# A change to a kernel

A Trainium2 kernel in raw Bass. Each change is traced through the code before it is run; then its result is given, and at the end why.

## The inputs

From the reference program:

~~~python
D_MODEL = 1024
BATCH = 1
SEQ = 256
DEPTH = 2
D_FF = 2816
NORM_EPS = 1e-6
N_BRANCH = 3
RW_HEADS = 8
RW_HEAD_DIM = 64
RW_WIDTH = RW_HEADS * RW_HEAD_DIM
RW_DECAY_RANK = 64
RW_ICL_RANK = 64
RW_VRES_RANK = 32
RW_GATE_RANK = 128
RW_GN_EPS = 64e-5
CV_CHANNELS = 512
CONV_TAPS = 31
CV_LN_EPS = 1e-5
MLA_HEADS = 8
MLA_Q_RANK = 384
MLA_KV_RANK = 256
MLA_NOPE = 64
MLA_ROPE = 32
MLA_QK = MLA_NOPE + MLA_ROPE
MLA_V = 64
ROPE_THETA = 10000.0
Q_BLOCK = 128
RW_COLS = 3 * RW_WIDTH + 2 * RW_DECAY_RANK + 2 * RW_ICL_RANK + RW_GATE_RANK
CV_COLS = 2 * CV_CHANNELS
MLA_COLS = MLA_Q_RANK + MLA_KV_RANK + MLA_ROPE
GATE_COLS = N_BRANCH * D_MODEL
N_IN = RW_COLS + CV_COLS + MLA_COLS + GATE_COLS
kernel_name = 'hybrid_rwkv7_conformer_mla_encoder'
~~~

The reference program's inputs, by name, type and shape:

~~~text
x: float32 [1, 256, 1024]
positions: int32 [1, 256]
norm_ffn1: float32 [2, 1024]
ffn1_w1: float32 [2, 1024, 2816]
ffn1_w3: float32 [2, 1024, 2816]
ffn1_w2: float32 [2, 2816, 1024]
norm_mix: float32 [2, 1024]
w_in: float32 [2, 1024, 6688]
rw_mu: float32 [2, 1920]
rw_w0: float32 [2, 2, 512]
rw_w_up: float32 [2, 2, 64, 512]
rw_a0: float32 [2, 2, 512]
rw_a_up: float32 [2, 2, 64, 512]
rw_g_up: float32 [2, 128, 512]
rw_k_k: float32 [2, 512]
rw_k_a: float32 [2, 512]
rw_r_k: float32 [2, 8, 64]
rw_v0: float32 [1, 512]
rw_v_down: float32 [1, 1024, 32]
rw_v_up: float32 [1, 32, 512]
rw_gn_g: float32 [2, 512]
rw_gn_b: float32 [2, 512]
rw_w_branch: float32 [2, 512, 1024]
cv_dw_w: float32 [2, 31, 512]
cv_dw_b: float32 [2, 512]
cv_ln_g: float32 [2, 512]
cv_ln_b: float32 [2, 512]
cv_w_branch: float32 [2, 512, 1024]
mla_q_norm: float32 [2, 384]
mla_w_uq: float32 [2, 384, 768]
mla_kv_norm: float32 [2, 256]
mla_w_ukv: float32 [2, 256, 1024]
mla_qk_q_g: float32 [2, 96]
mla_qk_k_g: float32 [2, 96]
mla_w_branch: float32 [2, 512, 1024]
w_o: float32 [2, 1024, 1024]
norm_ffn2: float32 [2, 1024]
ffn2_w1: float32 [2, 1024, 2816]
ffn2_w3: float32 [2, 1024, 2816]
ffn2_w2: float32 [2, 2816, 1024]
~~~

## The kernel

This version passes the check below. Parts that the changes do not touch are left out, as marked.

~~~python
import numpy as np
from contextlib import ExitStack
import concourse.bass as bass
import concourse.mybir as mybir
F = mybir.dt.float32
R = mybir.dt.float32r
BF = mybir.dt.bfloat16
ALU = mybir.AluOpType
ACT = mybir.ActivationFunctionType
AX = mybir.AxisListType
P = 128
D = 1024
S = 256
DEPTH = 2
FF = 2816
KC = D // P
NFF = FF // P
NT = S // P
# ... lines 19 to 22 left out
RW = H * HD
RC = RW // P
# ... lines 25 to 33 left out
LEVELS = 6
# ... lines 35 to 45 left out
RAW, HL = 3, 3
# ... lines 47 to 53 left out
BRANCH_ORDER = (2, 1, 0)
# ... lines 55 to 82 left out
def constants():
# ... lines 84 to 115 left out
    lev = np.zeros((P, 2, LEVELS - 1, C))
    for n in range(LEVELS):
# ... lines 118 to 125 left out
    sc = np.ones((P, 2, S))
# ... lines 127 to 135 left out
PIECES = KC
PAIRS = RC
FILL_A = {"latent squares": 12, "latents normed": 24, "squares": 20, "inverse": 10, "turned": 12, "scored": 20}
for _p in range(PAIRS):
# ... lines 140 to 151 stand in the diff
        self.pieces, self.done = 0, 0
    def at(self, point, lag=0):
        assert self.points.pop(0) == point, point
        self.pieces += self.plan[point]
        while self.done < self.pieces // self.unit - lag:
            next(self.work)
            self.done += 1
# ... lines 159 to 163 left out
class Steps:
# ... lines 165 to 167 left out
    def mark(self, key):
        self.n += 1
        assert key not in self.now, key
        self.now[key] = self.n
        return self.sem, 1
    def at(self, key):
        if self.known is None:
            return self.sem, 1
        total, values = self.known[self.name]
        return self.sem, self.layer * total + values[key]
    def counted(self):
        return self.n, self.now
def program(nc, x, pos, stream, vecs, cst_in, msk_in, lora, wuq_in, wukv_in, out, known):
    ctx = ExitStack()
    with ctx:
# ... lines 183 to 199 left out
        gs = sb("gs", [P, 2, S])
# ... lines 201 to 213 left out
        banks = ctx.enter_context(nc.psum_tensor("banks", [P, 8, 512], F))
        bank = [banks[:, i, :] for i in range(8)]
# ... lines 216 to 230 left out
        merged = view(4 * Q1, KC, S)
# ... lines 232 to 269 left out
        kr = view(M0 + 4 * Q1, RC, NT, 2, P)
# ... lines 271 to 273 left out
        tk = view(M0 + 8 * Q1, 3, NT, RW)
# ... lines 275 to 289 left out
        def cc(name, n, at=0, rows=P):
# ... lines 291 to 308 left out
        tile_used = sem("tile_used")
# ... lines 310 to 319 left out
        vec = Steps(sem("vector_step"), "vec", known)
        act = Steps(sem("scalar_step"), "act", known)
        ten = Steps(sem("tensor_step"), "ten", known)
        poo = Steps(sem("pool_step"), "poo", known)
# ... lines 324 to 349 left out
                sp.wait_ge(vec.sem, 1 if known is None else (DEPTH - 1) * known["vec"][0] +
                           known["vec"][1][("residual", 1, m)])
# ... lines 352 to 354 left out
        def _(pool):
# ... lines 356 to 358 left out
            def first_norm(base):
                for c in range(1, KC - 1):
# ... lines 361 to 364 left out
                    nc.gpsimd.tensor_tensor(fsq[:, 0, :], fsq[:, 0, :], fsq[:, c, :], ALU.add).then_inc(first_sums, 1)
            def norm(i):
                for c in range(1, KC - 1):
                    pool.wait_ge(*act.at(("squares", i, c)))
                    if c > 1:
                        pool.wait_ge(*poo.at(("sums", i, c - 1)))
                    settled(pool)
                    nc.gpsimd.tensor_tensor(fsq[:, 0, :], fsq[:, 0, :], fsq[:, c, :], ALU.add)\
                        .then_inc(*poo.mark(("sums", i, c)))
# ... lines 374 to 376 left out
            pool.wait_ge(*vec.at(("g lo", 0, 2)))
# ... lines 378 to 385 left out
            for c in range(KC):
                nc.gpsimd.tensor_tensor(fsq[:, c, :], xT[:, c, :], rstd[:, 1, :], ALU.mult)\
                    .then_inc(*poo.mark(("x normed", c)))
            pool.wait_ge(*vec.at(("h lo", KC - 1)))
            settled(pool)
            nc.gpsimd.memset(upad[:, :, 0:HALF], 0.0).then_inc(*poo.mark("pad left"))
            nc.gpsimd.memset(upad[:, :, HALF + S:], 0.0).then_inc(*poo.mark("pad right"))
            pool.wait_ge(*act.at("cv mean"))
            settled(pool)
            for c in range(RC):
                nc.gpsimd.tensor_tensor(cvo[:, c, :], cvo[:, c, :], cv_st[:, 0, :], ALU.subtract)\
                    .then_inc(*poo.mark(("cv centred", c)))
            pool.wait_ge(*vec.at("cv inverse"))
            pool.wait_ge(*act.at("cv squares"))
            pool.wait_ge(*poo.at(("cv centred", RC - 1)))
            settled(pool)
            for c in range(RC):
                nc.gpsimd.tensor_tensor(cvo[:, c, :], cvo[:, c, :], cv_st[:, 1, :], ALU.mult)\
                    .then_inc(*poo.mark(("cv normed", c)))
            for c in range(RC):
                pool.wait_ge(*act.at(("cv weighted", c)))
                settled(pool)
                nc.gpsimd.tensor_tensor(cvo[:, c, :], cvo[:, c, :], cv_sq[:, c, :], ALU.mult)\
                    .then_inc(*poo.mark(("cv act", c)))
            for c in range(RC):
                pool.wait_ge(*act.at(("u hi", 1, c)))
                pool.wait_ge(*poo.at(("cv act", c)))
                settled(pool)
                nc.gpsimd.tensor_tensor(c_lo[:, c, :], cvo[:, c, :], c_hi[:, c, :].bitcast(F), ALU.subtract)\
                    .then_inc(*poo.mark(("u", 1, c)))
            norm(2)
            pool.wait_ge(*vec.at(("hx lo", 2, KC - 1)))
# ... lines 418 to 426 left out
        def _(pe):
# ... lines 428 to 454 left out
            def norm(i):
# ... lines 456 to 459 left out
                else:
                    pe.wait_ge(*act.at(("squares", i, KC - 1)))
                    pe.wait_ge(*poo.at(("sums", i, KC - 2)))
# ... lines 463 to 465 left out
            def ffn(f, tile0):
# ... lines 467 to 478 left out
                for b in range(KC * NFF):
# ... lines 480 to 483 left out
                    if m == 0:
                        pe.wait_ge(*vec.at(("g lo", f, j)))
# ... lines 486 to 496 left out
            first_tiles(lambda k: vec.at(("hx lo", 1, k)), hx_hi, hx_lo,
# ... lines 498 to 502 left out
            def tile_pieces(n, o):
                pe.wait_ge(lo_ready, L * TILES + n + 1 + RAW)
                for k in range(KC):
                    if n == T_CV:
                        pe.wait_ge(*vec.at(("h lo", k)))
# ... lines 508 to 511 left out
                    yield
            def fill_a():
                for n in range(T_CV, T_BR):
                    if n < T_RW:
# ... lines 516 to 518 left out
                        yield from tile_pieces(n, bank[6 + c % 2][:, e * S:(e + 1) * S])
                    else:
                        i = n - T_RW
                        if i < 2:
                            pe.wait_ge(*vec.at(("glu", RC - 2 + i)))
                        else:
                            pe.wait_ge(*act.at(("column", n - 2)))
# ... lines 526 to 534 stand in the diff
                        if late:
                            pe.wait_ge(*vec.at(("merge", BRANCH_ORDER[back // KC], back % KC)))
                            yield from tile_pieces(gates + e, bank[bank0 + (c + e) % nb][:, S:2 * S])
                    pe.wait_ge(lo_ready, L * TILES + y + 1 + RAW)
                    for e in range(2):
# ... lines 540 to 548 stand in the diff
                            if e == 1 and k == RC - 1:
                                last.then_inc(tile_used, 1)
                            yield
                    if not late:
                        for e in range(2):
                            yield from tile_pieces(gates + e, bank[bank0 + (c + e) % nb][:, S:2 * S])
            def fill_r():
                pe.wait_ge(*act.at(("column", T_VD - 1)))
# ... lines 557 to 563 stand in the diff
            fa.at("latent squares")
            pe.wait_ge(*act.at("latent squares"))
            for a, b, o in ((0, QC, 0), (QC, QC + KVC, S)):
                for c in range(a, b):
                    m = TE.matmul(bank[0][:, o:o + S], cc("ones", P), sq_lat[:, c, :], start=c == a, stop=c == b - 1)
            m.then_inc(*ten.mark("latent norms"))
            fa.at("latents normed")
# ... lines 571 to 592 left out
            m.then_inc(*ten.mark("k turned"))
# ... lines 594 to 610 left out
            m.then_inc(*ten.mark("sums"))
# ... lines 612 to 634 left out
            m.then_inc(*ten.mark("q turned"))
# ... lines 636 to 710 left out
            for d in range(2):
                if d == 0:
# ... lines 713 to 716 left out
                    m.then_inc(*ten.mark("key sums"))
# ... lines 718 to 737 left out
                    pe.wait_ge(*vec.at("values"))
# ... lines 739 to 744 left out
                pe.wait_ge(*vec.at(("kr kk", d)))
# ... lines 746 to 753 left out
                for i in range(3):
                    if i:
                        pe.wait_ge(*vec.at(("bt" if i == 1 else "kt", d)))
                    for t in range(NT):
# ... lines 758 to 761 left out
                        m.then_inc(*ten.mark(("tk", d, q)))
                fr.at(("tk", d))
                pe.wait_ge(*act.at(("tk", d, 5)))
                pe.wait_ge(*vec.at(("kr", d)))
                for q in QUADS:
# ... lines 767 to 769 left out
                    order = [(*m, t, e) for t in range(NT) for i in range(2) for m in members(q)[i::2]
                             for e in range(2)]
                    for x, h, r, j, t, e in order:
# ... lines 773 to 775 left out
                    for x, h, r, j, t, e in order:
# ... lines 777 to 779 left out
                    m.then_inc(*ten.mark(("pairs", d, q)))
                    for x, h, r, j, t, e in order:
# ... lines 782 to 786 left out
                    m.then_inc(*ten.mark(("turned pairs", d, q)))
                    fr.at(("pairs", d, q))
                both = [(x, t, i, slice(HD * i, HD * i + HD), slice(HD - HD * i, P - HD * i))
                        for x in range(4) for t in range(NT) for i in range(2)]
                for lv in range(1, LEVELS):
                    for q in QUADS:
                        pe.wait_ge(*vec.at(("g2", d, 1) if lv == 1 and q == 0 else ("mn", d, q, lv - 1)))
                        settled(pe)
                        for x, t, i, e, f in both:
# ... lines 796 to 801 stand in the diff
                        for x, t, i, e, f in both:
                            o = slice((x * NT + t) * C, (x * NT + t + 1) * C)
                            if lv < LEVELS - 1:
                                TE.matmul(bank[3 * q + 1 + i][e, o], mn[f, i, 4 * q + x, t, :], zz[f, 4 * q + x, t, :],
# ... lines 806 to 808 left out
                        m.then_inc(*ten.mark(("mz", d, q, lv)))
# ... lines 810 to 816 left out
                for q in QUADS:
                    pe.wait_ge(*vec.at(("mn", d, q, LEVELS - 1)))
                    settled(pe)
                    for x, h, _, _ in members(q):
                        for t in range(NT):
                            for i, (e, f) in enumerate(halves):
                                m = TE.matmul(bank[3 * q + 1][e, (x % 4 * NT + t) * C:(x % 4 * NT + t + 1) * C],
                                              mn[f, i, x, t, :], tk[f, 0, t, h * HD:(h + 1) * HD],
# ... lines 825 to 867 left out
                if d == 0:
                    pe.wait_ge(*act.at(("sw", 1)))
                    lora(1, 1, (2, 5))
                    pe.wait_ge(*vec.at(("conv", *CONV_TAPS[-1][::-1])))
# ... lines 872 to 907 left out
            m.then_inc(*ten.mark("gn mean"))
# ... lines 909 to 916 left out
            pe.wait_ge(*act.at("gn squares"))
            for j in range(RC):
                m = TE.matmul(bank[0][0:H, 0:S], cc("es", H, j * SUMS), tB[:, j, :], start=j == 0, stop=j == RC - 1)
            m.then_inc(*ten.mark("gn sums"))
            fr.at("gn sums")
            pe.wait_ge(*vec.at("gn inverse"))
# ... lines 923 to 926 left out
            m.then_inc(*ten.mark("gn spread"))
            for _ in branch_pieces(2, 0, 4, 4, u_hi, u_lo):
                pass
            pe.wait_ge(*vec.at(("merge", 0, KC - 3)))
            first_tiles(lambda k: vec.at(("m lo", k)), m_hi, m_lo,
                        [(L * TILES + T_WO + e, (T_WO + e) % HL, bank[4 + e][:, 0:S], True) for e in range(2)])
            for c in range(2, KC):
                pe.wait_ge(*vec.at(("x mixed", c - 4) if c >= 4 else ("merge", 0, KC - 4 + c)))
# ... lines 935 to 943 left out
        def _(sc):
            SE = nc.scalar
            def hi(L, m):
                sc.wait_ge(raw_in[m % RAW], (L * (TILES // RAW) + (m // RAW + 1)) * 16)
                sc.wait_ge(tile_used, L * TILES + (m + 1))
                SE.copy(whi[:, m % HL, :], raw[:, m % RAW, :]).then_inc(hi_ready, 1)
# ... lines 950 to 959 left out
            def used(n):
                sc.wait_ge(tile_used, L * TILES + n + 1 + HL)
            def chunk(i, c):
# ... lines 963 to 968 left out
                sc.wait_ge(*vec.at(("residual", 0, c) if i == 1 else ("x mixed", c)))
                SE.mul(hx_hi[:, c, :], xT[:, c, :], vv("norm_mix" if i == 1 else "norm_ffn2", c))\
                    .then_inc(*act.mark(("hx hi", i, c)))
# ... lines 972 to 978 left out
            def ffn(f, tile0):
                def sig(j):
                    sc.wait_ge(*vec.at(("ab", f, j)))
                    SE.activation(g_s[:, j % 2, :], ab[:, j % 3, 0, :], ACT.Sigmoid).then_inc(*act.mark(("sig", f, j)))
                def g_round(j):
                    sc.wait_ge(*vec.at(("glu", f, j)))
                    SE.copy(gg[:, j, 0, :], g_f[:, j % 2, :]).then_inc(*act.mark(("g hi", f, j)))
# ... lines 986 to 997 left out
                for n in range(NFF):
# ... lines 999 to 1001 left out
                    if f == 0 and n == ROPE_AT + 11:
# ... lines 1003 to 1006 left out
                        SE.preload_act_table(ACT.Sigmoid)
            def h_round(c):
                sc.wait_ge(*poo.at(("x normed", c)))
                SE.mul(h_hi[:, c, :], fsq[:, c, :], vv("norm_mix", c)).then_inc(*act.mark(("h hi", c)))
            ffn(0, T_FFN1)
            hi(L, T_MLA + HL)
            root(1)
            hi(L, T_MLA + 1 + HL)
            hi(L, T_MLA + 2 + HL)
            for a, b in ((0, 2), (2, 5), (5, KC)):
                for c in range(a, b):
                    h_round(c)
                hi(L, T_MLA + (3 if a == 0 else 4 if a == 2 else 5) + HL)
            def fill_a():
                for n in range(T_CV, T_BR):
                    src = bank[6 + (n - T_RW) % 2]
                    used(n)
                    if n < T_RW:
                        if (n - T_CV) % 2:
# ... lines 1026 to 1028 left out
                            SE.activation(gs[:, c % 2, :], bank[6 + c % 2][:, S:2 * S], ACT.Sigmoid)\
                                .then_inc(*act.mark(("column", n)))
                    elif n < T_VD:
                        i = n - T_RW
                        sc.wait_ge(*(vec.at(("mixed", i - 4) if i >= 4 else "pp edges")))
                        SE.copy(pp[:, i % 4, 1:S + 1], src[:, 0:S])
                        SE.mul(pt[:, i % 4, :], src[:, 0:S], mus[:, 0, i:i + 1]).then_inc(*act.mark(("column", n)))
                    else:
                        sc.wait_ge(*vec.at(("mixed", N_RW - 1)))
                        SE.copy(wag[0:32, 3, :], src[0:32, 0:S]).then_inc(*act.mark(("column", n)))
                    hi(L, n + HL)
                    yield
            def branch_tiles(order, b, bank0, nb):
# ... lines 1042 to 1047 stand in the diff
                    yield
                    for e in range(2):
                        back = KC * order + c + e - 2
                        if back >= 0:
                            sc.wait_ge(*vec.at(("merge", BRANCH_ORDER[back // KC], back % KC)))
                        else:
                            sc.wait_ge(*vec.at(("glu", RC + back)))
                        used(n + 2 if order == 2 else n + 1 + e)
                        SE.activation(gs[:, e, :], bank[bank0 + (c + e) % nb][:, S:2 * S], ACT.Sigmoid)\
                            .then_inc(*act.mark(("gate", b, c + e)))
                        if order < 2 or e == 1:
                            hi(L, n + 1 + e + HL)
                        if order == 2 and c + e >= 2:
                            m_round(c + e - 2)
                        yield
            def m_round(c):
                sc.wait_ge(*vec.at(("merge", 0, c)))
                SE.copy(m_hi[:, c, :], merged[:, c, :]).then_inc(*act.mark(("m hi", c)))
            def fill_r():
                yield from branch_tiles(0, 2, 6, 2)
                yield from branch_tiles(1, 1, 6, 2)
            fa = Filling(FILL_A, fill_a(), PIECES)
            fr = Filling(FILL_R, fill_r(), PIECES)
# ... lines 1071 to 1074 left out
            fa.at("latent squares")
# ... lines 1076 to 1079 left out
            fa.at("latents normed")
            pairs = lambda b: bank[b].rearrange("p (j t) -> p j t", j=2)
            for g in range(2):
                sc.wait_ge(*ten.at(("k", g)))
                SE.copy(kn[:, 2 * g:2 * g + 2, :], pairs(2 + g)).then_inc(*act.mark(("k", g)))
# ... lines 1085 to 1087 left out
            SE.copy(qr, pairs(0)).then_inc(*act.mark("q rotary"))
            sc.wait_ge(*act.at("q rotary"))
            SE.activation(qr_sq, qr, ACT.Square)
            for g in range(2):
                sc.wait_ge(*ten.at(("q", g)))
                SE.copy(qn[:, 2 * g:2 * g + 2, :], pairs(4 + g)).then_inc(*act.mark(("q", g)))
# ... lines 1094 to 1099 left out
            fa.at("squares")
            sc.wait_ge(*ten.at("sums"))
# ... lines 1102 to 1104 left out
            fa.at("inverse")
            fa.at("turned")
# ... lines 1107 to 1113 left out
                    SE.activation(prob[p % 2][:, e, t, :], bank[e][:, t * S:(t + 1) * S], ACT.Exp,
                                  bias=mx[:, p % 2, i:i + 1], scale=SCALE, accum_out=mx[:, p % 2, 4 + i:5 + i])\
                        .then_inc(*act.mark(("exp", p, i)))
            def u_round(j):
# ... lines 1118 to 1142 stand in the diff
            SE.preload_act_table(ACT.Sqrt)
            sc.wait_ge(*ten.at("key sums"))
            SE.activation(rn_rw[0:H, 0, :], bank[4][0:H, 0:S], ACT.Sqrt).then_inc(*act.mark("key rms"))
            SE.preload_act_table(ACT.Sigmoid)
            fr.at("key sums")
            def sw(d, two_banks):
                sc.wait_ge(*ten.at(("lora", d, 0)))
                for c in range(RC):
                    m = SE.activation(tA[:, c, :], bank[two_banks[c // 2]][:, (c % 2) * S:(c % 2 + 1) * S], ACT.Sigmoid,
                                      bias=vv("w0", d * RC + c))
                m.then_inc(*act.mark(("sw", d)))
            def icl(d, two_banks):
                sc.wait_ge(*ten.at(("lora", d, 1)))
                for c in range(RC):
                    m = SE.activation(tB[:, c, :], bank[two_banks[c // 2]][:, (c % 2) * S:(c % 2 + 1) * S], ACT.Sigmoid,
# ... lines 1158 to 1171 left out
            for d in range(2):
                if d == 0:
# ... lines 1174 to 1177 left out
                    for c in range(RC):
                        m = SE.activation(nu[:, c, :], bank[4 + c // 2][:, (c % 2) * S:(c % 2 + 1) * S], ACT.Sigmoid,
                                          bias=vv("v0", c))
                    m.then_inc(*act.mark("nu"))
                    SE.activation(wag[:, 2, :], wag[:, 2, :], ACT.Sigmoid).then_inc(*act.mark("wag gate"))
                    fr.at("nu")
                if d == 0:
                    exps_of(0)
                    ends(0)
                    SE.preload_act_table(ACT.Sigmoid)
                if d == 0:
                    fr.at("values")
# ... lines 1190 to 1193 left out
                fr.at(("kr", d))
                for q in range(6):
                    sc.wait_ge(*ten.at(("tk", d, q)))
                    SE.copy(tk[:, q // NT, q % NT, :], bank[q][:, :]).then_inc(*act.mark(("tk", d, q)))
                fr.at(("tk", d))
                if d:
                    for c in range(RC):
                        sc.wait_ge(*poo.at(("cv normed", c)))
                        SE.activation(cv_sq[:, c, :], cvo[:, c, :], ACT.Sigmoid, bias=vv("ln_b", c), scale=vv("ln_g", c))\
# ... lines 1203 to 1207 left out
                                              scale=vv("ln_g", i)).then_inc(*act.mark(("cv weighted", i)))
                if d:
                    for c in range(RC):
                        sc.wait_ge(*poo.at(("cv act", c)))
# ... lines 1212 to 1217 stand in the diff
                    SE.copy(slots(gv, q), bank[3 * q]).then_inc(*act.mark(("gv", d, q)))
                for q in QUADS:
                    sc.wait_ge(*ten.at(("x", d, q)))
                    SE.copy(slots(xs, q), bank[3 * q + 1]).then_inc(*act.mark(("x", d, q)))
# ... lines 1222 to 1235 left out
                if d == 0:
                    sc.wait_ge(*poo.at(("cv centred", RC - 1)))
                    SE.activation(cv_sq, cvo, ACT.Square).then_inc(*act.mark("cv squares"))
                fr.at(("state", d, 2))
                if d == 0:
# ... lines 1241 to 1245 left out
                    SE.preload_act_table(ACT.Sigmoid)
            fr.at("sums over")
            sc.wait_ge(*vec.at("gn centred"))
            SE.activation(tB, osum, ACT.Square).then_inc(*act.mark("gn squares"))
            SE.preload_act_table(ACT.Sqrt)
            sc.wait_ge(*ten.at("gn sums"))
            SE.activation(rn_rw[0:H, 1, :], bank[0][0:H, 0:S], ACT.Sqrt, bias=cc("eps", 1, 1, H), scale=1.0 / HD)\
                .then_inc(*act.mark("gn rms"))
# ... lines 1254 to 1256 left out
            for c in range(RC):
                sc.wait_ge(*vec.at(("rw out", c)))
                SE.copy(u_hi[:, c, :], osum[:, c, :]).then_inc(*act.mark(("u hi", 0, c)))
# ... lines 1260 to 1271 left out
        def _(ve):
            V = nc.vector
            TT, TS, STT = V.tensor_tensor, V.tensor_scalar, V.scalar_tensor_tensor
            def lo(L, m):
                ve.wait_ge(hi_ready, L * TILES + (m + 1))
                TT(wlo[:, m % HL, :], raw[:, m % RAW, :], whi[:, m % HL, :].bitcast(F), ALU.subtract)\
                    .then_inc(lo_ready, 1)
            for i in range(RAW):
                V.memset(gs[:, 0, i:i + 1], 0.0).then_inc(lo_ready, 1)
# ... lines 1281 to 1293 left out
            def used(n):
                ve.wait_ge(tile_used, L * TILES + n + 1 + HL)
            def hx_rest(i, c):
# ... lines 1297 to 1300 left out
                else:
                    ve.wait_ge(*act.at(("hx hi", i, c)))
                m = STT(hx_lo[:, c, :], xT[:, c, :], vv(w, c), hx_hi[:, c, :].bitcast(F), ALU.mult, ALU.subtract)
                m.then_inc(*((first_lo, 1) if i == 0 else vec.mark(("hx lo", i, c))))
# ... lines 1305 to 1349 left out
            def ffn(f, tile0):
# ... lines 1351 to 1359 left out
                def g_rest(j):
                    ve.wait_ge(*act.at(("g hi", f, j)))
                    TT(gg[:, j, 1, :], g_f[:, j % 2, :], gg[:, j, 0, :].bitcast(F), ALU.subtract)\
                        .then_inc(*vec.mark(("g lo", f, j)))
# ... lines 1364 to 1403 left out
            def h_rest(c):
                ve.wait_ge(*act.at(("h hi", c)))
                STT(h_lo[:, c, :], fsq[:, c, :], vv("norm_mix", c), h_hi[:, c, :].bitcast(F), ALU.mult, ALU.subtract)\
                    .then_inc(*vec.mark(("h lo", c)))
# ... lines 1408 to 1413 left out
            lo(L, T_MLA + 2 + HL)
            latent(2)
            for i, a, b in ((3, 0, 2), (4, 2, 5), (5, 5, KC)):
                for c in range(a, b):
                    h_rest(c)
                lo(L, T_MLA + i + HL)
# ... lines 1420 to 1422 left out
            def shift_mix(i):
# ... lines 1424 to 1427 left out
                TT(nb[:, c, :], pp[:, c, 0:S], pp[:, c, 2:S + 2], ALU.add).then_inc(*vec.mark(("sum", i)))
                ve.wait_ge(*vec.at(("sum", i)))
                STT(dst[:, c, :], nb[:, c, :], mus[:, 1, i:i + 1], pt[:, c, :], ALU.mult, ALU.add)\
                    .then_inc(*vec.mark(("mixed", i)))
            def fill_a():
                for n in range(T_CV, T_BR):
                    if T_RW <= n < T_VD:
                        shift_mix(n - T_RW)
                    lo(L, n + HL)
                    if n < T_RW and (n - T_CV) % 2:
                        c = (n - T_CV) // 2
                        ve.wait_ge(*act.at(("column", n)))
                        ve.wait_ge(*poo.at("pad right"))
                        TT(upad[:, RC - 1 - c, HALF:HALF + S], gs[:, c % 2, :], bank[6 + c % 2][:, 0:S], ALU.mult)\
                            .then_inc(*vec.mark(("glu", c)))
                    if n >= T_RW:
                        conv(2)
                    yield
            def branch_tiles(order, b, bank0, nb):
# ... lines 1447 to 1452 stand in the diff
                    yield
                    for e in range(2):
                        ve.wait_ge(*act.at(("gate", b, c + e)))
                        y = bank[bank0 + (c + e) % nb][:, 0:S]
                        if order == 0:
                            if c + e == 0:
                                ve.wait_ge(*vec.at(("mixed", N_RW - 1)))
                            TT(merged[:, c + e, :], gs[:, e, :], y, ALU.mult).then_inc(*vec.mark(("merge", b, c + e)))
                        else:
                            TT(gs[:, e, :], gs[:, e, :], y, ALU.mult).then_inc(*vec.mark(("gated", b, c + e)))
                            ve.wait_ge(*vec.at(("gated", b, c + e)))
                            TT(merged[:, c + e, :], merged[:, c + e, :], gs[:, e, :], ALU.add)\
                                .then_inc(*vec.mark(("merge", b, c + e)))
                        if order < 2 or e == 1:
                            lo(L, n + 1 + e + HL)
                        if order == 2 and c + e >= 2:
                            m_rest(c + e - 2)
                        yield
            def fill_r():
                yield from branch_tiles(0, 2, 6, 2)
                yield from branch_tiles(1, 1, 6, 2)
            def m_rest(c):
                ve.wait_ge(*act.at(("m hi", c)))
                TT(m_lo[:, c, :], merged[:, c, :], m_hi[:, c, :].bitcast(F), ALU.subtract)\
                    .then_inc(*vec.mark(("m lo", c)))
            taps = list(CONV_TAPS)
            def conv(count):
                for t, c in [taps.pop(0) for _ in range(min(count, len(taps)))]:
                    src = upad[:, RC - 1 - c, t:t + S]
                    if t == 0:
                        ve.wait_ge(*vec.at(("glu", c)))
                        m = TS(cvo[:, c, :], src, vv("cv_w", c * TAPS), vv("cv_b", c), ALU.mult, ALU.add)
                    else:
                        ve.wait_ge(*vec.at(("conv", c, t - 1)))
                        m = STT(cvo[:, c, :], src, vv("cv_w", c * TAPS + t), cvo[:, c, :], ALU.mult, ALU.add)
                    m.then_inc(*vec.mark(("conv", c, t)))
            fa = Filling(FILL_A, fill_a(), PIECES)
# ... lines 1490 to 1506 left out
            ve.wait_ge(*ten.at("k turned"))
# ... lines 1508 to 1510 left out
            TT(kr0, kr0, krt, ALU.add).then_inc(*vec.mark("k rotated"))
# ... lines 1512 to 1517 left out
            pairs = lambda b: bank[b].rearrange("p (j t) -> p j t", j=2)
            ve.wait_ge(*ten.at("q rotary spread"))
            STT(qr, qr, vv("qk_q_r"), pairs(1), ALU.mult, ALU.mult).then_inc(*vec.mark("q rotary normed"))
            ve.wait_ge(*ten.at("k rotary spread"))
            ve.wait_ge(*vec.at("k rotated"))
            TT(kro, pairs(3), kr0.unsqueeze(1).broadcast_to([P, 2, S]), ALU.mult).then_inc(*vec.mark("k rotary normed"))
            for g in range(2):
                ve.wait_ge(*ten.at(("k spread", g)))
                STT(kn[:, 2 * g:2 * g + 2, :], kn[:, 2 * g:2 * g + 2, :], vv("qk_k_n"), pairs(4 + g), ALU.mult, ALU.mult)\
                    .then_inc(*vec.mark(("k normed", g)))
            two = lambda a: a[:, :].unsqueeze(1).broadcast_to([P, 2, S])
            ve.wait_ge(*ten.at("q turned"))
            TT(qrt, pairs(1), two(sinT), ALU.mult).then_inc(*vec.mark("q sine part"))
            TT(qr, qr, two(cosT), ALU.mult).then_inc(*vec.mark("q cosine part"))
            ve.wait_ge(*vec.at("q cosine part"))
            TT(qr, qr, qrt, ALU.add).then_inc(*vec.mark("q rotated"))
            for g in range(2):
                ve.wait_ge(*ten.at(("q spread", g)))
                STT(qn[:, 2 * g:2 * g + 2, :], qn[:, 2 * g:2 * g + 2, :], vv("qk_q_n"), pairs(2 - 2 * g),
                    ALU.mult, ALU.mult).then_inc(*vec.mark(("q normed", g)))
            fa.at("turned")
# ... lines 1539 to 1552 left out
            def u_rest(j):
                ve.wait_ge(*act.at(("u hi", 2, j)))
                TT(u_lo[:, j, :], bank[4 + j % 2][:, 0:S], u_hi[:, j, :].bitcast(F), ALU.subtract)\
                    .then_inc(*vec.mark(("u", 2, j)))
# ... lines 1557 to 1573 stand in the diff
            TS(rn_rw[0:H, 0, :], rn_rw[0:H, 0, :], 1e-12, None, ALU.max).then_inc(*vec.mark("key floor"))
            ve.wait_ge(*vec.at("key floor"))
            V.reciprocal(rn_rw[0:H, 0, :], rn_rw[0:H, 0, :]).then_inc(*vec.mark("key inverse"))
            fr.at("key sums")
            kr_kk = kr[:, :, :, 0, :].rearrange("p c t (e n) -> p (c t) e n", e=2)[:, :, ::-1, :]
            by_chunks = lambda a: a.rearrange("p c (t e n) -> p (c t) e n", e=2, t=NT)
            kr_r = kr[:, :, :, 1, :]
            by_tile = lambda a: a.rearrange("p c (t q) -> p c t q", t=NT)
            def decays(d):
                ve.wait_ge(*act.at(("sw", d)))
                for c in range(RC):
# ... lines 1585 to 1587 left out
                    m = V.tensor_tensor_scan(o_, m_, s_, 0.0, ALU.mult, ALU.add)
# ... lines 1589 to 1591 left out
            def products_kk(d):
                ve.wait_ge(*act.at(("wx", d)))
                TT(kr_kk, by_chunks(kk), by_chunks(tD), ALU.mult).then_inc(*vec.mark(("kr kk", d)))
            def kdir(d):
                return kk if d else kds
            def rates(d):
# ... lines 1598 to 1601 left out
                for c in range(RC):
                    m = TS(kt[:, c, :], tB[:, c, :], -1.0, vv("k_a", c), ALU.add, ALU.mult)
                m.then_inc(*vec.mark(("ka", d)))
            def keys(d):
                ve.wait_ge(*vec.at(("ka", d)))
                if d:
                    ve.wait_ge(*vec.at(("kr kk", d)))
                STT(kdir(d), kt, 1.0, k_, ALU.add, ALU.mult).then_inc(*vec.mark(("kdir", d)))
# ... lines 1610 to 1613 left out
            for d in range(2):
                if d == 0:
# ... lines 1616 to 1627 left out
                    STT(v_, v_diff, vv("keep"), v_, ALU.mult, ALU.add).then_inc(*vec.mark("values"))
# ... lines 1629 to 1640 left out
                TT(kr_r, by_tile(r_), by_tile(tA), ALU.mult).then_inc(*vec.mark(("kr", d)))
                fr.at(("kr", d))
                ve.wait_ge(*vec.at(("kt", d)))
                ve.wait_ge(*vec.at(("kr", d)))
# ... lines 1645 to 1648 left out
                for q in QUADS:
                    quad = slice(4 * q, 4 * q + 4)
                    ve.wait_ge(*ten.at(("pairs", d, q)))
# ... lines 1652 to 1656 left out
                    ve.wait_ge(*ten.at(("turned pairs", d, q)))
# ... lines 1658 to 1669 left out
                    TT(mn4, mn4, one.unsqueeze(1).unsqueeze(1).broadcast_to([P, 2, 4 * NT, C]), ALU.add)\
                        .then_inc(*vec.mark(("mn", d, q, 0)))
                    fr.at(("pairs", d, q))
                for lv in range(1, LEVELS):
                    o = LEV + (d * (LEVELS - 1) + lv - 1) * C
                    mask = msk[:, o:o + C].unsqueeze(1).broadcast_to([P, 4 * NT, C])
                    for q in QUADS:
                        ve.wait_ge(*ten.at(("z", d, q, lv)))
                        TT(zz[:, 4 * q:4 * q + 4].rearrange("p x t n -> p (x t) n"),
                           bank[3 * q].rearrange("p (x n) -> p x n", n=C), mask, ALU.mult)\
                            .then_inc(*vec.mark(("z", d, q, lv)))
                    if d == 0:
                        conv(4)
                    elif lv == 1:
                        TT(v_diff, v_, vfirst[:, :, :], ALU.subtract).then_inc(*vec.mark("first difference"))
                    elif lv == 2:
                        ve.wait_ge(*vec.at("first difference"))
                        STT(vfirst[:, :, :], v_diff, vv("first"), vfirst[:, :, :], ALU.mult, ALU.add)\
                            .then_inc(*vec.mark("first values"))
                    elif lv == 3:
                        TT(kds, kds, kk, ALU.add).then_inc(*vec.mark("kds"))
                    elif lv == 4:
                        ve.wait_ge(*vec.at("kds"))
                        for c in range(RC):
                            m = STT(kds[:, c, :], kds[:, c, :], vv("r_k", c), r_[:, c, :], ALU.mult, ALU.mult)
                        m.then_inc(*vec.mark("bonus terms"))
                    for q in QUADS:
                        ve.wait_ge(*ten.at(("mz", d, q, lv)))
# ... lines 1698 to 1703 stand in the diff
                if d == 0:
                    ve.wait_ge(*vec.at(("conv", *CONV_TAPS[-1][::-1])))
                for q in QUADS:
                    ve.wait_ge(*ten.at(("o", d, q)))
                    half = lambda n: banks[:, 3 * q:3 * q + 2, n * S:(n + 1) * S].rearrange("p e (x n) -> p e x n", n=C)
                    w = kr[:, 2 * q:2 * q + 2].rearrange("p j t i (e n) -> p (j t) i e n", e=2)[:, :, 1]
# ... lines 1710 to 1714 left out
                    else:
                        TT(w, w, half(1), ALU.add).then_inc(*vec.mark(("o", d, q)))
# ... lines 1717 to 1749 left out
            ve.wait_ge(*ten.at("gn mean"))
# ... lines 1751 to 1754 left out
            m.then_inc(*vec.mark("gn centred"))
# ... lines 1756 to 1760 left out
            ve.wait_ge(*act.at("gn rms"))
            V.reciprocal(rn_rw[0:H, 1, :], rn_rw[0:H, 1, :]).then_inc(*vec.mark("gn inverse"))
            fr.at("gn sums")
            ve.wait_ge(*ten.at("gn spread"))
            ve.wait_ge(*vec.at("bonus"))
            ve.wait_ge(*vec.at("gn centred"))
            half_bank = lambda b0, c: bank[b0 + c // 2][:, (c % 2) * S:(c % 2 + 1) * S]
            for i in range(RC + 3):
                if i < RC:
                    c = i
                    STT(osum[:, c, :], osum[:, c, :], vv("gn_g", c), half_bank(0, c), ALU.mult, ALU.mult)\
                        .then_inc(*vec.mark(("gn normed", c)))
                if 0 <= i - 1 < RC:
                    c = i - 1
                    ve.wait_ge(*vec.at(("gn normed", c)))
                    STT(osum[:, c, :], osum[:, c, :], vv("gn_b", c), tC_[:, c, :], ALU.add, ALU.add)\
                        .then_inc(*vec.mark(("gn bonus", c)))
                if 0 <= i - 2 < RC:
# ... lines 1779 to 1781 left out
                    ve.wait_ge(*vec.at(("gn bonus", c)))
                    TT(osum[:, c, :], osum[:, c, :], half_bank(2, c), ALU.mult).then_inc(*vec.mark(("rw out", c)))
                if i >= 3:
                    c = i - 3
                    ve.wait_ge(*act.at(("u hi", 0, c)))
# ... lines 1787 to 1793 left out
            for c in range(KC):
                used(T_WO + c)
                TT(xT[:, c, :], xT[:, c, :], bank[4 + c % 4][:, 0:S], ALU.add).then_inc(*vec.mark(("x mixed", c)))
# ... lines 1797 to 1805 left out
def laid_out(inputs):
# ... lines 1807 to 1815 left out
    for l in range(DEPTH):
# ... lines 1817 to 1835 left out
            T[T_CV + 2 * c] = col(w_in, RW_COLS + c * P)
            T[T_CV + 2 * c + 1] = col(w_in, RW_COLS + CV + c * P)
        for order, b in enumerate(BRANCH_ORDER):
            t0 = T_BR + order * (RC + KC)
# ... lines 1840 to 1846 stand in the diff
        for c in range(KC):
            T[T_WO + c] = col(a["w_o"][l], c * P)
        def put(name, v, at=0):
            v = v.reshape(-1, P).T if v.size % P == 0 else np.pad(v, (0, P - v.size))[:, None]
# ... lines 1851 to 1899 left out
~~~

## The check

Each version is built for the chip and then run in the instruction-level simulator with its race detector on. The run must end, and the outputs must be finite and agree with the reference within bounds. A version can fail by a data race, a semaphore race, a deadlock, NaN or inf, wrong values, a read of memory that it has not written, or a refusal by the build. The simulator fills memory that was never written with NaN and refuses most reads of bytes that still belong to an earlier tile. The race detector takes semaphore waits and drains, with what follows from them, as order. Queue order serves between TensorE's matmuls and transposes, except in the row-tile case below; on another engine it does not order a compute instruction's write after an earlier compute instruction's read, whatever the distance. It also counts as data races, when nothing orders them, two engines on one PSUM bank and 32-partition quadrant, reads included; two matmuls from different row tiles of one tiling mode into one bank and quadrant; and two Pool instructions in which different Q7 cores both read or both write the same 16 partitions, the cores being counted from each operand's start partition. A wait on an engine's compute instruction covers its earlier compute instructions. Most reads of SBUF or PSUM bytes last written under another tensor's name are refused, padding included.

## Change 1, to the kernel above

~~~diff
--- before.py
+++ after.py
@@ -140,12 +140,17 @@
     FILL_A.update({("pair", _p): 8, ("turned pair", _p): 6, ("mixed pair", _p): 9 + _p % 2})
 FILL_R = {"key sums": 6, "decay": 8, "nu": 5, "values": 13}
 for _d in range(2):
-    FILL_R.update({("kr", _d): (14, 4)[_d], ("tk", _d): (4, 6)[_d], ("pairs", _d, 0): (5, 12)[_d],
-                   ("pairs", _d, 1): (6, 14)[_d], ("x", _d): (4, 20)[_d], ("o", _d): (3, 16)[_d]})
+    FILL_R.update({("kr", _d): (14, 4)[_d], ("tk", _d): (4, 6)[_d], ("pairs", _d, 0): (4, 12)[_d],
+                   ("pairs", _d, 1): (4, 12)[_d]})
+    FILL_R.update({("level", _d, lv): (1, 2)[_d] for lv in range(1, LEVELS)})
+    FILL_R.update({("x", _d): (4, 16)[_d], ("o", _d): (3, 12)[_d]})
     FILL_R.update({("state", _d, i): n for i, n in enumerate(((2, 4, 4), (10, 8, 6))[_d])})
-FILL_R.update({"sums over": 8, "gn sums": 10})
+FILL_R.update({"sums over": 8, "gn sums": 8})
+FILL_R["pairs", 0, 1] += PIECES * 2 * (RC + KC) - sum(FILL_R.values())
 assert sum(FILL_A.values()) == PIECES * (T_BR - T_CV)
 assert sum(FILL_R.values()) == PIECES * 2 * (RC + KC)
+def gates_first(order, c):
+    return order == 2 or (order == 1 and c == 0)
 class Filling:
     def __init__(self, plan, work, unit):
         self.plan, self.work, self.unit, self.points = plan, work, unit, list(plan)
@@ -526,9 +531,9 @@
                         yield from tile_pieces(n, bank[6 + i % 2][:, 0:S])
             def branch_pieces(order, b, bank0, nb, hi, lo):
                 t0 = T_BR + order * (RC + KC)
-                late = order == 2
                 for c in range(0, KC, 2):
                     n = t0 + 3 * (c // 2)
+                    late = gates_first(order, c)
                     y, gates = (n + 2, n) if late else (n, n + 1)
                     for e in range(2):
                         back = KC * order + c + e - nb
@@ -540,9 +545,11 @@
                         back = KC * order + c + e - nb
                         if back >= 0 and not late:
                             pe.wait_ge(*vec.at(("merge", BRANCH_ORDER[back // KC], back % KC)))
+                        if late and order == 1:
+                            pe.wait_ge(*act.at(("gate", b, c + e)))
                         for k in range(RC):
                             if late and c + e == 0:
-                                pe.wait_ge(*vec.at(("u", b, k)))
+                                pe.wait_ge(*(vec if b == 0 else poo).at(("u", b, k)))
                             w = slice((RC * e + k) * P, (RC * e + k + 1) * P)
                             last = products(bank[bank0 + (c + e) % nb][:, 0:S], whi[:, y % HL, w], wlo[:, y % HL, w],
                                             hi[:, k, :], lo[:, k, :], k == 0, k == RC - 1)
@@ -557,7 +564,6 @@
                 pe.wait_ge(*act.at(("column", T_VD)))
                 pe.wait_ge(*vec.at(("u", 2, RC - 1)))
                 yield from branch_pieces(0, 2, 6, 2, u_hi, u_lo)
-                pe.wait_ge(*poo.at(("u", 1, RC - 1)))
                 yield from branch_pieces(1, 1, 6, 2, c_hi, c_lo)
             fa = Filling(FILL_A, fill_a(), 1)
             fr = Filling(FILL_R, fill_r(), 1)
@@ -796,6 +802,7 @@
                             m = TE.matmul(bank[3 * q][f, (x * NT + t) * C:(x * NT + t + 1) * C],
                                           g1[e, 4 * q + x, t, 0, :], mn[e, i, 4 * q + x, t, :], start=True, stop=True)
                         m.then_inc(*ten.mark(("z", d, q, lv)))
+                    fr.at(("level", d, lv))
                     for q in QUADS:
                         pe.wait_ge(*vec.at(("z", d, q, lv)))
                         settled(pe)
@@ -1042,6 +1049,17 @@
                 t0 = T_BR + order * (RC + KC)
                 for c in range(0, KC, 2):
                     n = t0 + 3 * (c // 2)
+                    if order == 1 and c == 0:
+                        for e in range(2):
+                            sc.wait_ge(*vec.at(("merge", BRANCH_ORDER[0], KC - 2 + e)))
+                            used(n + e)
+                            SE.activation(gs[:, e, :], bank[bank0 + e][:, S:2 * S], ACT.Sigmoid)\
+                                .then_inc(*act.mark(("gate", b, e)))
+                            hi(L, n + e + HL)
+                            yield
+                        hi(L, n + 2 + HL)
+                        yield
+                        continue
                     hi(L, n + HL)
                     if order == 2:
                         hi(L, n + 1 + HL)
@@ -1118,25 +1136,25 @@
                 sc.wait_ge(*ten.at(("attended", j)))
                 SE.copy(u_hi[:, j, :], bank[4 + j % 2][:, 0:S]).then_inc(*act.mark(("u hi", 2, j)))
             exps(0)
-            fa.at("scored", 1)
+            fa.at("scored")
             for p in range(PAIRS):
                 if p + 1 < PAIRS:
                     exps(p + 1)
-                fa.at(("pair", p), 1)
+                fa.at(("pair", p))
                 if p >= 2:
                     sc.wait_ge(*ten.at(("attended", p - 2)))
                 for e in range(2):
                     sc.wait_ge(*ten.at(("probT", p, e)))
                     SE.copy(probT[p % 2][:, e, :, :], bank[2 + e][:, :].rearrange("p (b t) -> p b t", b=2))\
                         .then_inc(*act.mark(("probT", p, e)))
-                fa.at(("turned pair", p), 1)
+                fa.at(("turned pair", p))
                 if p == PAIRS - 1:
                     for c in range(RC):
                         sc.wait_ge(*vec.at(("mixed", RC + c)))
                         m = SE.activation(tA[:, c, :], k_[:, c, :], ACT.Square, scale=vv("k_k", c))
                     m.then_inc(*act.mark("key squares"))
                 u_round(p)
-                fa.at(("mixed pair", p), 1)
+                fa.at(("mixed pair", p))
             fa.finish()
             sc.wait_ge(*vec.at(("mixed", N_RW - 1)))
             SE.activation(wag[:, 0, :], wag[:, 0, :], ACT.Tanh).then_inc(*act.mark("wag"))
@@ -1212,6 +1230,8 @@
                         SE.copy(c_hi[:, c, :], cvo[:, c, :]).then_inc(*act.mark(("u hi", 1, c)))
                 for q in QUADS:
                     fr.at(("pairs", d, q))
+                for lv in range(1, LEVELS):
+                    fr.at(("level", d, lv))
                 slots = lambda a, q: a[:, 4 * q:4 * q + 4].rearrange("p x t n -> p (x t n)")
                 for q in QUADS:
                     sc.wait_ge(*ten.at(("gv", d, q)))
@@ -1447,6 +1467,21 @@
                 t0 = T_BR + order * (RC + KC)
                 for c in range(0, KC, 2):
                     n = t0 + 3 * (c // 2)
+                    if order == 1 and c == 0:
+                        for e in range(2):
+                            lo(L, n + e + HL)
+                            yield
+                        used(n + 2)
+                        for e in range(2):
+                            ve.wait_ge(*act.at(("gate", b, e)))
+                            TT(gs[:, e, :], gs[:, e, :], bank[bank0 + e][:, 0:S], ALU.mult)\
+                                .then_inc(*vec.mark(("gated", b, e)))
+                            ve.wait_ge(*vec.at(("gated", b, e)))
+                            TT(merged[:, e, :], merged[:, e, :], gs[:, e, :], ALU.add)\
+                                .then_inc(*vec.mark(("merge", b, e)))
+                        lo(L, n + 2 + HL)
+                        yield
+                        continue
                     lo(L, n + HL)
                     if order == 2:
                         lo(L, n + 1 + HL)
@@ -1557,17 +1592,17 @@
             conv(6)
             pair_max(0)
             pair_probs(0)
-            fa.at("scored", 1)
+            fa.at("scored")
             for p in range(PAIRS):
                 if p + 1 < PAIRS:
                     pair_max(p + 1)
-                fa.at(("pair", p), 1)
+                conv(4)
+                fa.at(("pair", p))
                 if p + 1 < PAIRS:
                     pair_probs(p + 1)
-                fa.at(("turned pair", p), 1)
+                fa.at(("turned pair", p))
                 u_rest(p)
-                fa.at(("mixed pair", p), 1)
-                conv(4)
+                fa.at(("mixed pair", p))
             fa.finish()
             TT(v_diff, vfirst[:, :, :], v_, ALU.subtract).then_inc(*vec.mark("v difference"))
             ve.wait_ge(*act.at("key rms"))
@@ -1698,6 +1733,7 @@
                         m4 = mn[:, :, 4 * q:4 * q + 4].rearrange("p i x t n -> p i (x t n)")
                         TT(m4, m4, banks[:, 3 * q + 1:3 * q + 3, :], ALU.subtract)\
                             .then_inc(*vec.mark(("mn", d, q, lv)))
+                    fr.at(("level", d, lv))
                 if d == 0:
                     conv(len(taps))
                 fr.at(("x", d))
@@ -1840,7 +1876,7 @@
             w = a[("rw_w_branch", "cv_w_branch", "mla_w_branch")[b]][l]
             for c in range(0, KC, 2):
                 n = t0 + 3 * (c // 2)
-                y, gates = (n + 2, n) if order == 2 else (n, n + 1)
+                y, gates = (n + 2, n) if gates_first(order, c) else (n, n + 1)
                 T[y] = np.concatenate([col(w, c * P), col(w, (c + 1) * P)], 1)
                 for e in range(2):
                     T[gates + e] = col(w_in, m0 + MLA_COLS + b * D + (c + e) * P)
~~~

### Trace

1. Diff in order.
   - Plan: FILL_R gets points ("level", d, lv), new counts and a correction on ("pairs",0,1); `gates_first` is added.
   - PE `branch_pieces`: `late` per c, a gate wait for order 1, and the per-k "u" wait picks vec or poo. The wait on ("u",1,RC-1) in `fill_r` goes. PE calls `fr.at(("level",d,lv))` between z and mz.
   - ScalarE and VectorE `branch_tiles`: a special case for order 1, c=0 (gs, banks 6 and 7, merged, hi/lo slots).
   - The lag of 1 goes from the `fa` points "scored", "pair", "turned pair" and "mixed pair"; `conv(4)` moves before "pair". Level points are added on both engines.
   - `laid_out` swaps the same tiles.

2. Plan sums. RC=4, KC=8, so 8*2*12 = 192 pieces in 24 tiles. The first four points give 6+8+5+13 = 32. d=0: 14+4+4+4+5+4+3+10 = 48, total 80. d=1: 4+6+12+12+10+16+12+24 = 96, total 176. 8+8 more gives 192. The correction is therefore 0, and the asserts hold. Updating an existing key keeps its dict place, so the order is pairs, level 1..5, x, o, state. PE calls pairs then level per lv; ScalarE calls both pairs then five levels; VectorE calls pairs in the quad loop, then level at each lv end, then x. All match `points.pop(0)`.

3. Step counts. The new ScalarE branch yields twice in the e loop and once after `hi(L, n + 2 + HL)`: 3. The VectorE branch also yields 3 times. The PE group has 8+8 gate pieces and 2*4 y pieces: 24. Both match three tiles of 8.

4. Tile layout. For order 1, c=0, host and PE both use `y, gates = (n + 2, n)`; c=2,4,6 and order 0 keep y first; order 2 stays gates first. The y matrix cannot be taken for a gate matrix.

5. PE at the new group (relative tiles 12, 13 gates, 14 y; pieces 96..119). Tile 12 waits `merge` with back = 8+0-2 = 6, (2,6); tile 13 waits (2,7). These merges follow both reads of banks 6 and 7. Then y e=0 waits gate(1,0), so ScalarE has left bank 6 before the y write; e=1 waits gate(1,1) for bank 7. The y start clears the bank's bits over the finished gate group, but the Trainium skill states that only bits are cleared, not data, so the gate half was safe even then.

6. Does the removed wait on poo u leave c_hi/c_lo open? The first reader is now piece 112, with `pe.wait_ge(*(vec if b == 0 else poo).at(("u", b, k)))` for k=0..3 while c+e==0. Pool marks ("u",1,c) after `act.at(("u hi", 1, c))`, so both halves are ordered. The gate tiles in between use the h operands. For order 2, b=0 still selects vec.

7. Does the new group deadlock? Cumulative points: tk1 90, pairs10 102, pairs11 114, levels 116,118,120,122,124, x1 140, o1 152.
   - PE in pairs10 runs pieces 90..101. Tile 12 needs merge(2,6), VectorE step 10, due at 88, so at tk1; lo 12 is from step 9.
   - In pairs11, tile 13 needs merge(2,7), VectorE step 11, due at 96: pairs10. Piece 112 needs lo 14 (also step 11) and gate(1,0), ScalarE step 12, which ScalarE runs at its own pairs11 after PE completes tile 12 at piece 103. No loop.
   - Pool u needs ScalarE's "u hi" copies, issued before ScalarE's pairs points.

8. Level points. VectorE's level(1,3) comes after mz lv=3; at 120 pieces it runs step 14: `used(n + 2)`, two merges, lo 17. PE finishes tile 14 at piece 119 in its own level(1,3), before mz. ScalarE step 14 supplies hi 17 at its level point, before the gv wait. PE's level(1,4) starts tile 15 at piece 120 and needs merge(1,0), from VectorE step 14 just before the lv=4 wait on z; PE has already issued z there. lo 15 came from step 12 at pairs11. No cycle.

9. Later trips: x1 covers pieces 124..139, lo 16 from step 13, lo 17 from step 14. At o1, piece 148 needs merge(1,3), step 17, due at 144, run at VectorE's o1; the old plan had that same dependence inside o1 (134..149). State points 162, 170, 176: tile 21 starts at 168 with merge(1,4) from step 19 and lo 21 from step 18. Tiles 22 and 23 use lo from steps 19 and 20. For d=0, tile 7 spans 56..63, so no step falls due in the levels; tile 9 (72..79) needs merge(2,4), step 7 at x0, and merge(2,5) at piece 76, step 8 at state(0,0).

10. One new stall: ScalarE and VectorE now run step 9 at state(0,2) (80 pieces; formerly 78), and step 21 at state(1,2). They wait there for PE's same point. The lines around PE's state points are left out; the printed lines show cv squares before ScalarE's point and no reverse dependence.

11. gs and merged. Step 12 writes gs[:,0] after merge(2,6), its last reader; step 13 uses gs[:,1] after merge(2,7). VectorE multiplies after the gate wait, with one PSUM input, then waits `gated` before the add; that own-engine wait also covers the old merge(2,e) write of merged. At c=2 ScalarE's back = 8 asks for merge(1,0) before overwriting gs[:,0]. PE's y at c=2 waits merge(1,0) and (1,1), so VectorE has left the banks.

12. Weight slots. hi(n+e+HL) waits tile_used for tile n+e; hi(n+2+HL) waits for tile n+2; lo waits hi_ready of its own m. Order 15, 16, 17 is monotone on both engines.

13. Row tiles and banks: the level pieces write banks 6 and 7; the quads use 3q..3q+2, banks 0..5. A wait and `settled(pe)` still precede mz.

14. Lag removal. Totals 98 at scored, 106, 112, 121, ..., 192. ScalarE's step n waits for tile n, which PE completes at the same point. PE starting tile n needs column n-2 and lo n, due a tile or more earlier; for 112..120 tile 14 needs step 12, done at pair 0 (106). Steps now come earlier than under the lag, so PE gains slack. The PE attention lines are left out, but ScalarE's preceding work (exps, probT, u_round) stays before the same points.

15. conv move. By "turned" 78 pieces give 9 steps, so all four glu marks (steps 1,3,5,7) precede any moved tap; the tap list is still popped in one order with own-engine waits. Cleared.

16. Forecast: no fault is found. The riskiest new access is PE's y write into bank 6 beside the gate read, closed by `pe.wait_ge(*act.at(("gate", b, c + e)))`. The remaining risk is a cycle through unprinted state-point lines.

Verdict before the run: it passes the check (chance of passing: 83 in 100).

### Result

The version passed the check. It also gave the right result on a Trainium2 chip.

## Why change 1 passed

A near version failed with a data race:

~~~text
PsumBankConflict: PSUM bank conflict (core 0): PE WRITE(banks) and the earlier Activation READ(banks) both use PSUM bank 6, partitions 0-31, and nothing orders them: the earlier instruction is Activation instruction #356 and engine PE is only synchronized with Activation instructions through #355.
Prior Instruction I-10219 : ACT Activation wait:S[tile_used]>=R[Activation_tmp_10216] out=[dt.float32@gs_set:[[512, 128], [1, 256]]] in=[dt.float32@banks_set+3328:[[4096, 128], [1, 256]], 0, 1, 0] func=ActivationFunctionType.Sigmoid  update:S[scalar_step]++1
[cut]
~~~

From that version to this one:

~~~diff
--- before.py
+++ after.py
@@ -546,4 +546,6 @@
                         if back >= 0 and not late:
                             pe.wait_ge(*vec.at(("merge", BRANCH_ORDER[back // KC], back % KC)))
+                        if late and order == 1:
+                            pe.wait_ge(*act.at(("gate", b, c + e)))
                         for k in range(RC):
                             if late and c + e == 0:
~~~

The riskiest place is the first group of order 1, which now runs its two gate tiles before its y tile. ScalarE's new case waits for an earlier merge and for `used(n + e)`, but not for y, and then reads `bank[bank0 + e][:, S:2 * S]`, so without a further wait the sigmoid can run while PE goes on to write y into `[:, 0:S]` of the same bank. The halves differ but the bank and quadrants are shared, which the message's rule and the Trainium skill's PSUM page both forbid.

The line that orders them is `pe.wait_ge(*act.at(("gate", b, c + e)))`: PE starts each y half only after that bank's sigmoid has finished.

The near version lacks exactly this line and the `if` above it. Its message shows a PE write to bank 6 against an Activation read at `banks_set+3328`, which is 6*512+256, bank 6's gate half, by a Sigmoid that waits on `tile_used`. PE was synchronised only through #355 and the reader is #356. The pair is likely gate(1,0) and the first y matmul.

Order 2 needs no such wait: its ScalarE waits `used(n + 2)`, the y tile, before reading. In the new case VectorE reads y only after `used(n + 2)` and the gate mark.

The trace in hindsight. The forecast was right. Step 5 decided it: it found the y write beside the gate read in banks 6 and 7 and closed it with the gate wait, the line that the near version lacks. Step 10 is false in its count: against the old plan, steps 8, 16, 18 and 22 also run one point earlier, at state(0,0), x1, o1 and "sums over", where they wait for tiles that PE finishes at the same point; the pass shows that no cycle comes of it. The recount gives 48, 80, 96, 176 and 192 pieces, and the points 90, 102, 114, 124, 140, 152, 162, 170 and 176. Step 10, on the state points, and step 14, on PE's attention code, rested partly on left-out lines; the pass settles both doubts about a cycle.

To carry over. When a reorder puts one engine's read of half a PSUM bank before another engine's write of the other half, look for a wait from that read to that write. A wait for the tile that filled the first half does not order the later write.
